# A change to a kernel

A Trainium2 kernel in raw Bass. Each change is traced through the code before it is run; then its result is given, and at the end why.

## The inputs

From the reference program:

~~~python
D_MODEL = 1024
BATCH = 1
SEQ = 512
DEPTH = 2
MEM_LEN = 256
RET_HEADS = 4
RET_DK = 64
RET_DV = 128
RET_CHUNK = 256
MOBA_HEADS = 4
MOBA_DH = 64
MOBA_BLOCK = 256
MOBA_TOPK = 3
MOBA_QCHUNK = 32
MEM_HEADS = 4
MEM_DH = 64
N_GROUPS = 4
EXPERTS_PER_GROUP = 4
N_EXPERTS = N_GROUPS * EXPERTS_PER_GROUP
TOPK_IN_GROUP = 2
EXPERT_FF = 512
EPS = 1e-6
PAD_MULT = 256
RET_QK = RET_HEADS * RET_DK
RET_V = RET_HEADS * RET_DV
MOBA_W = MOBA_HEADS * MOBA_DH
MEM_W = MEM_HEADS * MEM_DH
D_MIX = RET_V + MOBA_W + MEM_W
IN_SPLITS = [RET_QK, RET_QK, RET_V, RET_V, MOBA_W, MOBA_W, MOBA_W, MEM_W]
D_IN = sum(IN_SPLITS)
SPLIT_POINTS = [int(v) for v in np.cumsum(IN_SPLITS)[:-1]]
kernel_name = "hymba_retention_moba_memory_hmoe"
_drawn_inputs = setup_inputs
def setup_inputs(seed: int = 0) -> dict:
    key = jax.random.key(seed)
    ks = jax.random.split(key, 24)
    f32 = jnp.float32
    def nrm(k, shape, fan_in):
        return jax.random.normal(k, shape, f32) * (fan_in ** -0.5)
    def gain(k, shape):
        return 1.0 + 0.02 * jax.random.normal(k, shape, f32)
    return {
        "x": jax.random.normal(ks[0], (BATCH, SEQ, D_MODEL), f32),
        "mem": jax.random.normal(ks[1], (BATCH, MEM_LEN, D_MODEL), f32),
        "norm1_g": gain(ks[2], (DEPTH, D_MODEL)),
        "w_in": nrm(ks[3], (DEPTH, D_MODEL, D_IN), D_MODEL),
        "ret_norm_g": gain(ks[4], (DEPTH, RET_HEADS, RET_DV)),
        "moba_qn_g": gain(ks[5], (DEPTH, MOBA_DH)),
        "moba_kn_g": gain(ks[6], (DEPTH, MOBA_DH)),
        "mem_norm_g": gain(ks[7], (DEPTH, D_MODEL)),
        "w_mem_kv": nrm(ks[8], (DEPTH, D_MODEL, 2 * MEM_W), D_MODEL),
        "mem_qn_g": gain(ks[9], (DEPTH, MEM_DH)),
        "mem_kn_g": gain(ks[10], (DEPTH, MEM_DH)),
        "w_out": nrm(ks[11], (DEPTH, D_MIX, D_MODEL), D_MIX),
        "norm2_g": gain(ks[12], (DEPTH, D_MODEL)),
        "w_router_grp": nrm(ks[13], (DEPTH, D_MODEL, N_GROUPS), D_MODEL),
        "b_router_grp": 0.01 * jax.random.normal(ks[14], (DEPTH, N_GROUPS), f32),
        "w_router_exp": nrm(ks[15], (DEPTH, D_MODEL, N_EXPERTS), D_MODEL),
        "b_router_exp": 0.01 * jax.random.normal(ks[16], (DEPTH, N_EXPERTS), f32),
        "w_exp_gate": nrm(ks[17], (DEPTH, N_EXPERTS, D_MODEL, EXPERT_FF), D_MODEL),
        "w_exp_up": nrm(ks[18], (DEPTH, N_EXPERTS, D_MODEL, EXPERT_FF), D_MODEL),
        "w_exp_down": nrm(ks[19], (DEPTH, N_EXPERTS, EXPERT_FF, D_MODEL), EXPERT_FF),
    }
def setup_inputs(seed=0):
    import zlib
    import numpy as np
    out = dict(_drawn_inputs(seed))
    spreads = {}
    factors = {'moba_qn_g': 4.79,
     'moba_kn_g': 4.806,
     'mem_norm_g': 5.296,
     'mem_qn_g': 7.809,
     'mem_kn_g': 8.0,
     'b_router_exp': 3.018,
     'ret_norm_g': 2.91}
    for name, (base, spread) in spreads.items():
        noise = np.random.default_rng([zlib.crc32(name.encode()), seed]).standard_normal(out[name].shape)
        drawn = base * np.exp(spread * noise) if base else spread * noise
        out[name] = __import__('jax').numpy.asarray(drawn.astype(out[name].dtype))
    for name, factor in factors.items():
        out[name] = (out[name] * factor).astype(out[name].dtype)
    return out
~~~

## The kernel

This version passes the check below. Parts that the changes do not touch are left out, as marked.

~~~python
import concourse.bass as bass
from concourse import mybir
from contextlib import ExitStack
DEPTH, SEQ, D, MEM = 2, 512, 1024, 256
D_IN, E_N, FF = 2560, 16, 512
NT = SEQ // 128
KT = D // 128
FT = FF // 128
H, DH = 4, 64
CH = 512
NS, NW = 8, 4
NX = 6
U_MEM, U_PROJ, U_OUT = 4, 20, 8
U_ATT = U_MEM + U_PROJ + U_OUT
U_E = 12
U_PASS = U_E * E_N
U_FIRST = 8
PAIRS = (E_N - 2) // 2
# ... lines 19 to 26 left out
EMPTY = 1048576.0
VALS = 4
# ... lines 29 to 37 left out
def build(nc, a, out):
# ... lines 39 to 42 left out
    with ctx:
        def sb(name, shape, dt=f32, scope=ctx):
            return scope.enter_context(nc.sbuf_tensor(name, shape, dt))
# ... lines 46 to 54 left out
        early = sb("early", [128, NS, D])
# ... lines 56 to 73 left out
        g_cols = sb("g_cols", [128, 2, DEPTH, KT])
# ... lines 75 to 92 left out
        prod = sb("prod", [128, NT, 16])
        td = sb("td", [128, NT])
        te = sb("te", [128, NT])
        wtok = sb("wtok", [128, 2, NT])
        enum = sb("enum", [128, 2, NT])
        one_e = sb("one_e", [128, 2, NT, 16])
# ... lines 99 to 101 left out
        pos = sb("pos", [128, 2, NT])
# ... lines 103 to 106 left out
        slots = sb("slots", [128, 129])
# ... lines 108 to 111 left out
        slot_pair = sb("slot_pair", [128, E_N], i32)
        slot_n = sb("slot_n", [128, 2, E_N])
# ... lines 114 to 118 left out
        ident = const("ident")
# ... lines 120 to 125 left out
        with ExitStack() as part:
            pq = {c: sb(f"proj{c}", [128, NT, CH], scope=part) for c in (0, 1, 4, 3)}
            pq[2] = pq[3]
            hd = sb("hd", [128, 3, 2, SEQ], scope=part)
# ... lines 130 to 142 left out
        with ExitStack() as part:
            sb("mT_below", [128, NT, CH], scope=part)
            mT_hi = sb("mT_hi", [128, KT, MEM], f32r, scope=part)
            mT_lo = sb("mT_lo", [128, KT, MEM], f32r, scope=part)
        with ExitStack() as part:
            xg = sb("xg", [128, 2, D], scope=part)
            xgT_hi = sb("xgT_hi", [128, 2, KT, 128], f32r, scope=part)
            xgT_lo = sb("xgT_lo", [128, 2, KT, 128], f32r, scope=part)
            sil = sb("sil", [128, FF], scope=part)
            hid = sb("hid", [128, FF], scope=part)
# ... lines 153 to 158 stand in the diff
        junk = probs[:, 0, :].bitcast(bf16)
        at_slot = [probs[:, q, 0:256].bitcast(bf16).rearrange("p (t c) -> p t c", t=NT) for q in range(2)]
# ... lines 161 to 169 stand in the diff
        sqr = probsT
        rot_a, rot_b = act[:, 2, 512:1024], act[:, 3, 512:1024]
# ... lines 172 to 179 left out
        bank = [ctx.enter_context(nc.psum_tensor(f"bank{i}", [128, 512], f32)) for i in range(8)]
        h2_d = nc.dram_tensor("h2_scratch", (SEQ, D), f32).ap()
        y_d = nc.dram_tensor("pair_rows", (2 * SEQ, D), f32).ap()
        def sem(name):
            return ctx.enter_context(nc.semaphore(name))
        s_const = sem("s_const")
        s_first_c = sem("s_first_c")
        s_cols_t = sem("s_cols_t")
# ... lines 188 to 196 left out
        s_used = sem("s_used")
        s_x = sem("s_x")
# ... lines 199 to 206 left out
        s_wr = sem("s_wr")
        s_h2st = sem("s_h2st")
# ... lines 209 to 215 stand in the diff
        s_act = sem("s_act")
        s_pool = sem("s_pool")
# ... lines 218 to 223 left out
        s_tr = sem("s_tr")
# ... lines 225 to 272 left out
        s_slot = sem("s_slot")
        s_dec = sem("s_dec")
        s_tail = sem("s_tail")
# ... lines 276 to 282 left out
        s_ht = sem("s_ht")
        s_hth = sem("s_hth")
# ... lines 285 to 291 stand in the diff
        class Chain:
            def __init__(self, eng, s):
# ... lines 294 to 300 left out
        def bc(ap, shape):
            return ap.to_broadcast(shape)
        def apart(eng):
            eng.sem_inc(s_apart, 1)
# ... lines 305 to 319 left out
        def make_hi(eng, at, n):
            base, loads, layer = at
            eng.wait_ge(s_stage[n % NS], loads + 16 * (n // NS + 1))
            eng.wait_ge(s_used, base + n + 1)
# ... lines 324 to 329 left out
        def out_hi(eng, at, k):
# ... lines 331 to 333 left out
            eng.activation(wx_hi[:, k, :], stage[:, n % NS, :], ACT.Copy).then_inc(s_hi, 1)
# ... lines 335 to 339 left out
        def ahead_hi(eng, at, n):
            base, loads, aside = at
            eng.wait_ge(s_stage[n % NS], loads + 16)
            eng.wait_ge(s_used, base + n + 1 - NW)
            eng.activation(x_hi[n], stage[:, n % NS, :], ACT.Copy).then_inc(s_hi, 1)
        def expert_hi(eng, at, n):
# ... lines 346 to 352 left out
            eng.wait_ge(s_used, base + (n + 1 if n < NW else n + 1 + NW - NX))
            eng.activation(x_hi[n % NX], src, ACT.Copy).then_inc(s_hi, 1)
        def expert_lo(eng, base, n, aside=False):
            src = early_unit(n) if aside and n in EARLY else stage[:, n % NS, :]
            eng.wait_ge(s_hi, base + n + 1)
            eng.tensor_tensor(x_lo[n % NX], src, x_hi[n % NX].bitcast(f32), ALU.subtract).then_inc(s_lo, 1)
        def make_lo(eng, base, layer, n):
            eng.wait_ge(s_hi, base + n + 1)
            if n < U_MEM + U_PROJ:
                for part_, gain in halves(layer, n):
                    ins = eng.scalar_tensor_tensor(out=w_lo[:, n % NW, part_], in0=stage[:, n % NS, part_], scalar=gain,
                                                   in1=w_hi[:, n % NW, part_].bitcast(f32),
                                                   op0=ALU.mult, op1=ALU.subtract)
            else:
                ins = eng.tensor_tensor(w_lo[:, n % NW, :], stage[:, n % NS, :],
                                        w_hi[:, n % NW, :].bitcast(f32), ALU.subtract)
# ... lines 369 to 376 stand in the diff
            passes = sp.alloc_register("sp_passes")
            sp.reg_mov(passes, 0)
            def load(base, n, src, split=2, aside=False):
# ... lines 380 to 382 left out
                sp.wait_ge(s_lo, base + (n + 1 + NS - former))
                apart(sp)
                dst = stage[:, n % NS, :].rearrange("p (k c) -> p k c", k=split)
                sp.dma_start(dst, src).then_inc(s_stage[n % NS], 16)
            def tiles(w, row, col):
                return w[row:row + 256, col:col + CH].rearrange("(k p) c -> p k c", p=128)
            def load_pass(base0, first):
# ... lines 390 to 405 left out
                    gate_up(base, e, n + 8, 4, aside)
                gate_up(base0, flat[0], 0, 0)
# ... lines 408 to 414 stand in the diff
                for k, (src, split) in enumerate(units):
                    sp.dma_start(early[:, k, :].rearrange("p (k c) -> p k c", k=split), src)\
                        .then_inc(s_early[k], 16)
                def turn(pair, aside):
                    base = sp.snap(base0 + pair * (2 * U_E))
                    for i in range(2):
                        step(base, held(sp, pair * 2 + (flat[0] + i + 1)), U_FIRST + U_E * i, aside)
                turns(sp, turn)
                end = sp.snap(base0 + PAIRS * 2 * U_E)
# ... lines 424 to 426 left out
            sp.dma_start(con[:, 0:N_FIRST], a["const_pack"][:, 0:N_FIRST]).then_inc(s_first_c, 16)
            for which, name in enumerate(("mem_norm_g", "norm1_g")):
                rows_ = slice(DEPTH * KT * which, DEPTH * KT * (which + 1))
                sp.dma_start(g_rows[rows_, :], a[name].rearrange("l (k p) -> (l k) p", p=128)).then_inc(s_first_c, 16)
            sp.wait_ge(s_begun, 1)
            for layer in range(DEPTH):
# ... lines 433 to 438 left out
                if layer == 0:
                    for t in range(NT):
                        sp.dma_start(x[:, t, :], a["x"][0, t * 128:(t + 1) * 128, :]).then_inc(s_xin[t], 16)
                for q, c in enumerate(CHUNKS):
                    for n in range(4):
# ... lines 444 to 449 stand in the diff
                flat[0] = layer * E_N
                load_pass(sp.snap(layer * U_ATT + U_ATT + p * U_PASS), True)
                sp.reg_add(passes, passes, 1)
                sp.wait_ge(s_rounds, layer + 1)
                apart(sp)
                rounds = rounds_of(sp)
                with sp.If(rounds > 1):
                    with sp.Fori(1, rounds) as r:
                        p2 = sp.snap(passes, min_val=1, max_val=NT * DEPTH)
                        load_pass(sp.snap(layer * U_ATT + U_ATT + p2 * U_PASS), False)
# ... lines 460 to 467 stand in the diff
        def _(pool):
            def load_memory():
                pool.dma_start(mem_rows, a["mem"][0].rearrange("(t p) d -> p t d", p=128)).then_inc(s_memx, 16)
            load_memory()
            pool.sem_inc(s_begun, 1)
            pool.memset(gp[:, :, :], NEG).then_inc(s_pad, 1)
            pool.memset(ep[:, :, :], NEG).then_inc(s_pad, 1)
            passes = pool.alloc_register("pool_passes")
# ... lines 476 to 494 stand in the diff
                pool.dma_start(r_bias[:, 0:4], row(a["b_router_grp"])).then_inc(s_small, 16)
                pool.dma_start(r_bias[:, 4:20], row(a["b_router_exp"])).then_inc(s_small, 16)
# ... lines 497 to 508 left out
                pool.wait_ge(s_tr, 12)
# ... lines 510 to 521 left out
                pool.sem_inc(s_rot, 1)
                pool.wait_ge(s_s, 24)
                pool.dma_start(g_ret[:, :], row(a["ret_norm_g"].rearrange("l h v -> l (h v)"))).then_inc(s_gain[3], 16)
                for t in range(2):
                    pool.tensor_tensor(kd[:, t, :].rearrange("p (h c) -> p h c", h=H),
                                       pq[0][:, t, 256:512].rearrange("p (h c) -> p h c", h=H),
                                       bc(kdec[:, t, :].unsqueeze(2), [128, H, DH]), ALU.mult).then_inc(s_kd, 1)
                pool.dma_start(gvec[:, :], row(a["norm2_g"])).then_inc(s_gain[2], 16)
                pool.wait_ge(s_gain[3], layer * 16 + 16)
                for t in range(NT):
                    pool.wait_ge(s_pev, 17 + t)
                    pool.tensor_tensor(pq[2][:, t, :], pq[2][:, t, :], g_ret[:, :], ALU.mult).then_inc(s_gate, 1)
                for t in range(NT):
                    pool.wait_ge(s_h2, t + 1)
# ... lines 536 to 542 stand in the diff
                    def gather(i, col):
                        pool.tensor_copy(tok_now[:, i, :], slot_tok[:, bass.ds(col, 1)]).then_inc(s_last, 1)
                    def gather_dma(i, rows):
                        pool.indirect_dma_start(
                            out=xg[:, i, :], out_offset=None, in_=h2_d,
                            in_offset=bass.IndirectOffsetOnAxis(ap=rows, axis=0),
                            bounds_check=SEQ - 1, oob_is_err=False).then_inc(s_xg[i], 16)
                    def landed(i, count):
# ... lines 551 to 560 stand in the diff
                            in_=ysb[:, i, :], in_offset=None,
                            bounds_check=2 * SEQ - 1, oob_is_err=False).then_inc(s_yst[i], 16)
                    pool.sem_inc(s_yfree, 1)
                    pool.wait_ge(s_memx, p * 16 + 16)
                    apart(pool)
                    with pool.If(r > 0):
                        gather_dma(0, slot_tok[:, 0:1])
                    with pool.Else():
                        pool.dma_start(spare[:, :], a["const_pack"][0:16, 0:2]).then_inc(s_xg[0], 16)
# ... lines 570 to 573 left out
                    with pool.Fori(0, E_N // 2 - 1) as pair:
                        e2 = pool.snap(pair * 2)
                        for i in range(2):
                            pool.wait_ge(s_xgt, e2 + (i + 1))
                            apart(pool)
                            gather(i, pair * 2 + (i + 2))
# ... lines 580 to 599 stand in the diff
            sc.activation(tint[:, :], eps, ACT.Copy, scale=eps)
            sc.wait_ge(s_cols, 1)
            passes = sc.alloc_register("act_passes")
            sc.reg_mov(passes, 0)
            loaded = sc.alloc_register("act_loaded")
            sc.reg_mov(loaded, 0)
# ... lines 606 to 609 left out
            for layer in range(DEPTH):
# ... lines 611 to 616 left out
                    sc.activation(dst, src, ACT.Sqrt, bias=eps, scale=1.0 / n).then_inc(s, 1)
                def bank_hi(j, b, dst):
# ... lines 619 to 625 stand in the diff
                    make_hi(sc, base, n)
                for k in range(4):
                    make_hi(sc, base, 4 + k)
                    for j in (2 * k, 2 * k + 1):
                        bank_hi(4 + j, X_BANK[j],
                                hT_hi[:, 4 * (j % 2):4 * (j % 2) + 4, 128 * k:128 * k + 128])
                sc.wait_ge(s_memx, p * 16 + 16)
# ... lines 633 to 639 stand in the diff
                sc.wait_ge(s_h1, 1)
                for t in range(2):
                    sc.wait_ge(s_used, base[0] + (U_MEM + NW))
                    sc.activation(ck[:, t, 0:256], bank[4 + t][:, 0:256], ACT.Copy, scale=rstd[:, t:t + 1])
                    sc.activation(cv[:, t, :], bank[4 + t][:, 256:512], ACT.Copy, scale=rstd[:, t:t + 1])\
                        .then_inc(s_mkve, 1)
                def evacuate(n, tiles=range(NT)):
                    for t in tiles:
                        if t < NT - 1:
                            sc.wait_ge(s_proj, 3 * n + t + 1)
                        else:
                            sc.wait_ge(s_used, base[0] + (U_MEM + 4 * n + 4 + NW))
# ... lines 652 to 655 left out
                def heads_hi(j, dst):
                    sc.wait_ge(s_tq, j + 1)
                    sc.activation(dst, bank[TURN_BANK[j]][:, :], ACT.Copy).then_inc(s_tqh, 1)
# ... lines 659 to 734 left out
                def x_copy(t, half):
# ... lines 736 to 738 left out
                    sc.activation(xT[t % 2][:, 4 * half:4 * half + 4, :],
                                  bank[half][:, :].rearrange("p (k c) -> p k c", k=4), ACT.Copy).then_inc(s_xc, 1)
# ... lines 741 to 760 left out
                with sc.Fori(0, rounds) as r:
                    p2 = sc.snap(passes, min_val=0, max_val=NT * DEPTH)
                    base_p = sc.snap(layer * U_ATT + U_ATT + p2 * U_PASS), ring(), False
                    sc.sem_inc(s_ye, 1)
# ... lines 765 to 775 left out
                    def hidden_hi(m):
                        sc.wait_ge(s_ht, m)
                        sc.activation(hidT_hi[:, :, :], bank[4][:, :].rearrange("p (k c) -> p k c", k=4),
                                      ACT.Copy).then_inc(s_hth, 1)
                    def silu(i, base, n):
                        sc.wait_ge(s_used, base + (n + NW))
                        sc.activation(sil[:, :], bank[(0, 6)[1 - i]][:, :], ACT.Silu).then_inc(s_sil, 1)
                    def results(m, i, base, n):
                        sc.wait_ge(s_yfree, m)
                        sc.wait_ge(s_used, base + (n + NW))
                        for q in range(2):
                            ins = sc.activation(ysb[:, 1 - i, 512 * q:512 * q + 512], bank[2 + q][:, :], ACT.Copy)
                        ins.then_inc(s_ye, 1)
# ... lines 789 to 816 left out
                    def turn(pair, aside):
                        base_e = sc.snap(base_p[0] + pair * (2 * U_E)), \
                            sc.snap(base_p[1] + (pair * (2 * U_E * per_unit) - passed[0])), aside
                        if aside:
                            for k in range(NS):
                                sc.wait_ge(s_early[k], p2 * 16 + 16)
                            passed[0] = 16
                        for k in range(2):
                            step(held(sc, pair * 2 + (k + 1)), (k + 1) % 2, base_e, U_FIRST + U_E * k)
                    turns(sc, turn)
                    end = sc.snap(base_p[0] + PAIRS * 2 * U_E), \
                        sc.snap(base_p[1] + (PAIRS * 2 * U_E * per_unit - passed[0])), False
                    step(E_N - 1, 1, end, U_FIRST, last=True)
                    silu(0, end[0], U_FIRST + U_E)
                    hidden_hi(E_N)
# ... lines 832 to 861 stand in the diff
                chain = Chain(dv, s_dve)
                iota = const("iota")
                def bank_lo(j, b, dst, hi):
                    dv.wait_ge(s_trh, j + 1)
                    dv.tensor_tensor(dst, bank[b][:, :].rearrange("p (k c) -> p k c", k=4), hi.bitcast(f32),
                                     ALU.subtract).then_inc(s_trl, 1)
                def hT_part(h, j):
                    return h[:, 4 * (j % 2):4 * (j % 2) + 4, 128 * (j // 2):128 * (j // 2) + 128]
                def norm(dst, src, col, s, gain):
                    dv.scalar_tensor_tensor(out=dst, in0=src, scalar=rstd[:, col:col + 1], in1=gain,
                                            op0=ALU.mult, op1=ALU.mult).then_inc(s, 1)
# ... lines 873 to 879 stand in the diff
                    make_lo(dv, base, layer, n)
                def split_x(k):
                    make_lo(dv, base, layer, 4 + k)
# ... lines 883 to 891 stand in the diff
                        split_x(t - 1)
                split_x(NT - 1)
# ... lines 894 to 917 left out
                def heads_lo(j, dst, hi):
                    dv.wait_ge(s_tqh, j + 1)
                    dv.tensor_tensor(dst, bank[TURN_BANK[j]][:, :], hi.bitcast(f32), ALU.subtract).then_inc(s_tqe, 1)
# ... lines 921 to 932 left out
                dv.sem_inc(s_ssq, 1)
# ... lines 934 to 940 left out
                dv.sem_inc(s_qn, 1)
# ... lines 942 to 947 left out
                dv.sem_inc(s_ssq, 1)
# ... lines 949 to 960 left out
                dv.sem_inc(s_qn, 1)
# ... lines 962 to 973 left out
                def tile_out(t):
# ... lines 975 to 978 left out
                    dv.tensor_tensor(act[:, t, 512:1024].rearrange("p (h c) -> p h c", h=8),
                                     bank[3][:, :].rearrange("p (h c) -> p h c", h=8),
                                     bc(rinv[:, t, :].unsqueeze(2), [128, 8, DH]), ALU.mult).then_inc(s_yev, 1)
                for j in range(24):
# ... lines 983 to 986 left out
                    if q < 2:
                        chain(dv.tensor_reduce(mx[:, 0:2], bank[j % 2][:, :].rearrange("p (g c) -> p g c", g=2),
                                               axis=AX.X, op=ALU.max))
                        dv.tensor_scalar(nmx[:, j % 2, :], mx[:, 0:2], -DH ** -0.5, None, ALU.mult).then_inc(s_mx, 1)
# ... lines 991 to 1008 left out
                def ret_squares(c):
                    for t in (2 * c, 2 * c + 1):
                        dv.wait_ge(s_rsq, t + 1)
                        dv.tensor_reduce(ssr[:, 4 * t:4 * t + 4], sqr[:, t % 2, :].rearrange("p (h c) -> p h c", h=H),
                                         axis=AX.X, op=ALU.add).then_inc(s_ssr, 1)
# ... lines 1014 to 1117 left out
                def choose(first, last):
                    dv.tensor_tensor(sel[:, first:last, :], one_e[:, 0, first:last, :], one_e[:, 1, first:last, :],
                                     ALU.add).then_inc(s_sel, 1)
# ... lines 1121 to 1130 left out
                dv.wait_ge(s_lit, layer * (VALS + 1) + VALS + 1)
                for t in range(NT - 1):
# ... lines 1133 to 1136 left out
                    if t == 1:
                        dv.wait_ge(s_g8, 1)
                        dv.tensor_tensor(wg[:, :, :], wr[:, :, :], bc(bank[5][:, 0:KT].unsqueeze(2), [128, KT, 20]),
                                         ALU.mult).then_inc(s_wg, 1)
# ... lines 1141 to 1155 left out
                def mark_slots(q, s):
                    dv.tensor_tensor(at_slot[q], bc(slots[:, 0:128].unsqueeze(1), [128, NT, 128]),
                                     bc(pos[:, q, :].unsqueeze(2), [128, NT, 128]), ALU.is_equal).then_inc(s, 1)
                def read_slots(table, s, done, n, after):
                    v = table.rearrange("p (e c) -> p e c", c=VALS)
                    dv.tensor_reduce(slot_n[:, 0, :], v[:, :, 0:VALS - 1], axis=AX.X, op=ALU.add).then_inc(s, 1)
                    dv.tensor_reduce(slot_n[:, 1, :], v, axis=AX.X, op=ALU.add).then_inc(s, 1)
                    if after is not None:
                        dv.wait_ge(*after)
                    dv.wait_ge(s, n + 1)
                    dv.tensor_scalar(slot_tok[:, :], slot_n[:, 0, :], EMPTY, None, ALU.add).then_inc(done, 1)
                    dv.wait_ge(s, n + 2)
                    dv.tensor_scalar(slot_pair[:, :], slot_n[:, 1, :], EMPTY, None, ALU.add).then_inc(done, 1)
                dv.tensor_tensor(marks[:, :, :, :].rearrange("p q t (e c) -> p (q t) e c", c=VALS),
                                 bc(one_e[:, :, :, :].rearrange("p q t e -> p (q t) e").unsqueeze(3),
                                    [128, 2 * NT, E_N, VALS]),
                                 bc(vals[:, :, :, :].rearrange("p q t c -> p (q t) c").unsqueeze(2),
                                    [128, 2 * NT, E_N, VALS]), ALU.mult).then_inc(s_at, 1)
# ... lines 1174 to 1183 left out
                dv.tensor_scalar(rounds_i[:, :], tmpr[:, 0:1], 1.0, None, ALU.add).then_inc(s_known, 1)
                dv.wait_ge(s_known, 1)
                dv.sem_inc(s_rounds, 1)
# ... lines 1187 to 1205 left out
                with dv.Fori(0, rounds) as r:
                    p2 = dv.snap(passes, min_val=0, max_val=NT * DEPTH)
# ... lines 1208 to 1221 left out
                    def hidden(m, i):
                        dv.wait_ge(s_sil, m)
                        dv.tensor_tensor(hid[:, :], bank[(1, 7)[1 - i]][:, :], sil[:, :], ALU.mult).then_inc(s_hid, 1)
                    def hidden_lo(m):
                        dv.wait_ge(s_hth, m)
                        dv.tensor_tensor(hidT_lo[:, :, :], bank[4][:, :].rearrange("p (k c) -> p k c", k=4),
                                         hidT_hi[:, :, :].bitcast(f32), ALU.subtract).then_inc(s_htl, 1)
# ... lines 1229 to 1239 left out
                    for n in range(NW, U_FIRST + 3):
                        expert_lo(dv, base_p, n)
                    rows_lo(1, 2)
                    for n in range(U_FIRST + 3, U_FIRST + 5):
                        expert_lo(dv, base_p, n)
                    def turn(pair, aside):
# ... lines 1246 to 1252 stand in the diff
                    hidden_lo(E_N)
                    dv.reg_mov(rounds, rounds_of(dv))
                    dv.tensor_scalar(pos[:, :, :], pos[:, :, :], -128.0, None, ALU.add).then_inc(s_tail, 1)
# ... lines 1256 to 1275 stand in the diff
            def three(dst, l_hi, l_lo, r_hi, r_lo, start, stop):
                pe.matmul(dst, l_hi, r_hi, start=start, stop=False)
# ... lines 1278 to 1287 left out
            def rows(src_hi, src_lo, base, n, j, banks, done=None, only=None, split=None):
                tiles = range(len(banks)) if only is None else [only]
                for t in tiles:
                    if t == 0:
                        pe.wait_ge(s_lo, base + n + 1 + NS)
                    if split is not None:
                        pe.wait_ge(s_trl, split[t])
                    ins = group(src_hi, src_lo, n, j, t, banks[t])
                    if t == len(banks) - 1:
                        ins.then_inc(s_used, 1)
                    elif j == 3 and done is not None:
                        ins.then_inc(done, 1)
            def turn(src, b, s, cols=4):
                for q in range(cols):
                    ins = pe.transpose(bank[b][:, 128 * q:128 * q + 128], src(q), ident)
                ins.then_inc(s, 1)
            def idle_work(b, count):
                for _ in range(count):
                    pe.matmul(bank[b][:, 0:128], ident, ident, start=True, stop=True)
            for layer in range(DEPTH):
                p = pe.snap(passes, min_val=0, max_val=NT * DEPTH)
                base = pe.snap(layer * U_ATT + p * U_PASS)
                if layer == 0:
                    idle_work(6, 6)
# ... lines 1312 to 1330 stand in the diff
                        pe.wait_ge(s_mkve, 2)
                    if n >= 2:
                        pe.wait_ge(s_pev, 4 * (n - 1))
                    for j in range(4):
# ... lines 1335 to 1339 left out
                        else:
                            rows(hT_hi, hT_lo, base, 4 + 4 * n + j, j, tuple(range(4 * (n % 2), 4 * (n % 2) + 4)),
                                 done=s_proj)
# ... lines 1343 to 1383 left out
                def scores(j):
# ... lines 1385 to 1388 left out
                    if q < 2:
                        for g in range(2):
                            both, out_ = cq_both[2 * g + q][:, t, :], bank[j % 2][:, 256 * g:256 * g + 256]
# ... lines 1392 to 1399 left out
                def turn_probs(j):
# ... lines 1401 to 1403 left out
                    turn(lambda q: probs[:, j % 2, 128 * q:128 * q + 128], 2, s_pt,
                         cols=4 if j % 6 < 2 else j // 6 + 1)
# ... lines 1406 to 1490 left out
                def out_units(t, n, units):
                    for j in units:
# ... lines 1493 to 1495 left out
                        for kk in range(2):
                            k = 2 * j + kk
                            cols = slice(512 * kk, 512 * kk + 512)
# ... lines 1499 to 1536 left out
                pe.transpose(bank[5][:, 0:KT], g8[:, :], ident[0:KT, 0:KT]).then_inc(s_g8, 1)
# ... lines 1538 to 1588 left out
                def slot_table(table, s, first, done):
# ... lines 1590 to 1594 left out
                    ins.then_inc(done, 1)
                slot_table(bank[6][:, 0:E_N * VALS], s_at, 2, s_tab)
                pe.reg_mov(rounds, 1)
                with pe.Fori(0, rounds) as r:
                    p2 = pe.snap(passes, min_val=0, max_val=NT * DEPTH)
                    base_p = pe.snap(layer * U_ATT + U_ATT + p2 * U_PASS)
                    def turn_rows(i, loaded):
                        pe.wait_ge(s_xg[i], loaded)
# ... lines 1603 to 1606 left out
                    def gate_up(i, base_e, n, first, count):
                        for k8 in range(first, first + count):
# ... lines 1609 to 1615 left out
                            ins.then_inc(s_used, 1)
# ... lines 1617 to 1621 left out
                    def down(m, base_e, n):
                        pe.wait_ge(s_htl, m)
                        pe.wait_ge(s_ye, m)
                        for k in range(FT):
# ... lines 1626 to 1631 left out
                            ins.then_inc(s_used, 1)
                    def step(m, i, base_e, n0, loaded, last=False):
# ... lines 1634 to 1638 left out
                        gate_up(i, base_e, n0 + 8, 4, 1)
                        if not last:
# ... lines 1641 to 1646 stand in the diff
                            ins = pe.transpose(bank[2 + k // 4][:, 128 * (k % 4):128 * (k % 4) + 128],
                                               xg[:, 0, 128 * k:128 * k + 128], ident)
# ... lines 1649 to 1663 left out
                    end = pe.snap(base_p + PAIRS * 2 * U_E)
                    step(E_N - 1, 1, end, U_FIRST, None, last=True)
                    idle_work(5, 6)
                    turn_hidden(E_N)
                    idle_work(5, 6)
                    down(E_N, end, U_FIRST + U_E)
                    pe.wait_ge(s_rounds, layer + 1)
                    apart(pe)
# ... lines 1672 to 1678 stand in the diff
        "w_exp_up", "w_exp_down"]
def _constants():
# ... lines 1681 to 1726 left out
~~~

## The check

Each version is built for the chip and then run in the instruction-level simulator with its race detector on. The run must end, and the outputs must be finite and agree with the reference within bounds. A version can fail by a data race, a semaphore race, a deadlock, NaN or inf, wrong values, a read of memory that it has not written, or a refusal by the build. The simulator fills memory that was never written with NaN and refuses most reads of bytes that still belong to an earlier tile.

## Change 1, to the kernel above

~~~diff
--- before.py
+++ after.py
@@ -153,6 +153,10 @@
             hidT_hi = sb("hidT_hi", [128, FT, 128], f32r, scope=part)
             hidT_lo = sb("hidT_lo", [128, FT, 128], f32r, scope=part)
             ysb = sb("ysb", [128, 2, D], scope=part)
+            own_lo = sb("own_lo", [128, D], f32r, scope=part)
+            tok_at = sb("tok_at", [128, SEQ], f32r, scope=part)
+            sb("probs_kept", [128, 2, 512], scope=part)
+            own_hi = sb("own_hi", [128, D], f32r, scope=part)
         x_hi = [w_hi[:, k, :] for k in range(NW)] + [more_hi[:, k, :] for k in range(NX - NW)]
         x_lo = [w_lo[:, k, :] for k in range(NW)] + [more_lo[:, k, :] for k in range(NX - NW)]
         ck = probsT
@@ -161,9 +165,11 @@
         own_rows = ckT[:, :, :].rearrange("p g c -> p (g c)").rearrange("p (t c) -> p t c", t=NT)
         mem_rows = pq[0][:, :, :].rearrange("p (t a) c -> p t (a c)", t=2)
         g_rows = early[0:2 * DEPTH * KT, 0, 0:128]
-        y_rows = [act[:, q, :] for q in range(4)] + \
-            [pq[3][:, 2 * q:2 * q + 2, :].rearrange("p a c -> p (a c)") for q in range(2)] + \
-            [hd[:, q, :, :].rearrange("p g c -> p (g c)") for q in (1, 2)]
+        y_rows = [early[:, q, :] for q in range(2 * NT)]
+        tiny = prod[:, :, :].rearrange("p t c -> p (t c)")
+        in_pass, w_own, w_pair = (tiny[:, 8 * i:8 * i + 8].rearrange("p (q t) -> p q t", q=2) for i in range(3))
+        w_last = tiny[:, 24:24 + NT]
+        LAST_BANK = ((0, 1), (2, 3), (0, 1), (2, 3))
         xT = [hd[:, 2, :, :].rearrange("p g c -> p (g c)").rearrange("p (k c) -> p k c", k=KT),
               probsT[:, :, :].rearrange("p a c -> p (a c)").rearrange("p (k c) -> p k c", k=KT)]
         sq = act[:, 2, 0:512]
@@ -209,7 +215,14 @@
         s_xg = [sem(f"s_xg{i}") for i in range(2)]
         s_yst = [sem(f"s_yst{i}") for i in range(2)]
         s_yg = [sem(f"s_yg{i}") for i in range(8)]
+        s_cmb = sem("s_cmb")
+        s_fill = sem("s_fill")
+        s_own_hi = sem("s_own_hi")
+        s_own_lo = sem("s_own_lo")
+        s_direct = sem("s_direct")
+        s_xd = sem("s_xd")
         s_first = sem("s_first")
+        s_share = sem("s_share")
         s_cb = sem("s_cb")
         s_known = sem("s_known")
         s_dve = sem("s_dve")
@@ -285,7 +298,6 @@
         s_htl = sem("s_htl")
         s_ye = sem("s_ye")
         s_yfree = sem("s_yfree")
-        s_cmb = sem("s_cmb")
         s_pair = sem("s_pair")
         s_last = sem("s_last")
         block = ctx.enter_context(nc.Block())
@@ -369,8 +381,9 @@
             ins.then_inc(s_lo, 1)
         def rounds_of(eng):
             return eng.value_load(rounds_i[0:1, 0:1], min_val=1, max_val=NT)
-        def meet(eng, p):
+        def arrive(eng):
             eng.sem_inc(s_arrive, 1)
+        def depart(eng, p):
             eng.wait_ge(s_go, p + 1)
         @block.sync
         def _(sp):
@@ -408,7 +421,9 @@
                 gate_up(base0, flat[0], 4, 4)
                 if first:
                     sp.wait_ge(s_used, base0 + NW)
-                    apart(sp)
+                else:
+                    sp.wait_ge(s_xd, sp.snap(passes, min_val=1, max_val=NT * DEPTH) * NT + NT)
+                apart(sp)
                 e = flat[0] + (2 * TURN_E + 1)
                 units = [(down_unit(e - 1, k), 1) for k in (1, 2, 3)] + \
                     [(gate_up_unit(e, k), 2) for k in (4, 5, 6, 7)] + [(gate_up_unit(e + 1, 0), 2)]
@@ -444,6 +459,9 @@
                         load(base, U_MEM + 4 * q + n, of(a["w_in"], 256 * n, CH * c))
                     if layer == q == 0:
                         sp.dma_start(con[:, N_FIRST:], a["const_pack"][:, N_FIRST:N_LIVE]).then_inc(s_const, 16)
+                if layer == 0:
+                    for q in range(2 * NT):
+                        sp.dma_start(y_d[128 * q:128 * q + 128, :], a["const_pack"][:, 0:D]).then_inc(s_fill, 16)
                 for q in range(2):
                     for n in range(4):
                         load(base, U_MEM + U_PROJ + 4 * q + n, of(a["w_out"], 256 * n, CH * q))
@@ -460,8 +478,10 @@
                         sp.reg_add(passes, passes, 1)
                 with sp.Else():
                     sp.nop()
+            done = sp.snap(passes, min_val=1, max_val=NT * DEPTH)
             for t in range(NT):
-                sp.wait_ge(s_x, 16 * DEPTH + 4 * (t + 1))
+                sp.wait_ge(s_xd, done * NT + (t + 1))
+                apart(sp)
                 sp.dma_start(out[0, t * 128:(t + 1) * 128, :], x[:, t, :]).then_inc(s_out, 16)
             sp.wait_ge(s_out, 16 * NT)
         @block.gpsimd
@@ -476,19 +496,10 @@
             pool.reg_mov(passes, 0)
             rounds = pool.alloc_register("pool_rounds")
             pool.dma_start(spare[:, :], a["const_pack"][0:16, 0:2]).then_inc(s_yst[1], 16)
-            def load_results():
-                for t in range(2):
-                    pool.wait_ge(s_yst[t], pool.snap(passes, min_val=1, max_val=NT * DEPTH) * 128 + 16 * t)
-                apart(pool)
-                for q in range(2 * NT):
-                    r0 = SEQ * (q % 2) + 128 * (q // 2)
-                    pool.dma_start(y_rows[q], y_d[r0:r0 + 128, :]).then_inc(s_yg[q], 16)
             for layer in range(DEPTH):
                 chain = Chain(pool, s_pool)
                 def row(w):
                     return w[bass.ds(layer, 1), :].rearrange("o n -> (o n)").partition_broadcast(128)
-                if layer > 0:
-                    load_results()
                 pool.wait_ge(s_const, 16)
                 for i, name in enumerate(("moba_qn_g", "moba_kn_g", "mem_qn_g", "mem_kn_g")):
                     pool.dma_start(g_head[:, i, :], row(a[name])).then_inc(s_small, 16)
@@ -536,7 +547,9 @@
                     pool.dma_start(h2_d[t * 128:(t + 1) * 128, :], act[:, t, :]).then_inc(s_h2st, 16)
                 pool.wait_ge(s_h2st, layer * 64 + 64)
                 apart(pool)
-                pool.wait_ge(s_slot, 1)
+                pool.wait_ge(s_slot, 2)
+                if layer == 0:
+                    pool.wait_ge(s_fill, 16 * 2 * NT)
                 pool.reg_mov(rounds, 1)
                 with pool.Fori(0, rounds) as r:
                     p = pool.snap(passes, min_val=0, max_val=NT * DEPTH)
@@ -551,10 +564,10 @@
                         pool.wait_ge(s_yst[i], count)
                         pool.sem_inc(s_yfree, 1)
                     def scatter(i, e2, col):
-                        pool.wait_ge(s_ye, e2 + (i + 2))
-                        apart(pool)
                         pool.tensor_copy(pair_now[:, i, :], slot_pair[:, bass.ds(col, 1)]).then_inc(s_pair, 1)
                         pool.wait_ge(s_pair, e2 + (i + 1))
+                        apart(pool)
+                        pool.wait_ge(s_ye, e2 + (i + 2))
                         apart(pool)
                         pool.indirect_dma_start(
                             out=y_d, out_offset=bass.IndirectOffsetOnAxis(ap=pair_now[:, i, :], axis=0),
@@ -580,20 +593,23 @@
                             pool.wait_ge(s_last, e2 + (i + 1))
                             apart(pool)
                             gather_dma(i, tok_now[:, i, :])
-                            landed(1 - i, p * 128 + pair * 16 + 16)
+                            landed(1 - i, p * (128, 112)[1 - i] + pair * 16 + 16)
                             scatter(i, e2, pair * 2 + i)
-                    landed(1, p * 128 + 8 * E_N)
                     scatter(0, E_N - 2, E_N - 2)
+                    pool.wait_ge(s_yst[1], p * 112 + 8 * E_N)
+                    apart(pool)
+                    pool.wait_ge(s_yst[0], p * 128 + 8 * E_N)
+                    apart(pool)
+                    for q in range(2 * NT):
+                        r0 = SEQ * (q % 2) + 128 * (q // 2)
+                        pool.dma_start(y_rows[q], y_d[r0:r0 + 128, :]).then_inc(s_yg[q], 16)
                     pool.wait_ge(s_xgt, E_N)
                     load_memory()
-                    pool.wait_ge(s_yst[0], p * 128 + 8 * E_N)
-                    scatter(1, E_N - 2, E_N - 1)
                     pool.wait_ge(s_arrive, p * 3 + 3)
                     apart(pool)
                     pool.sem_clear(range(s_first.num, s_last.num + 1))
                     pool.sem_inc(s_go, 1)
                     pool.reg_add(passes, passes, 1)
-            load_results()
         @block.scalar
         def _(sc):
             sc.wait_ge(s_first_c, 48)
@@ -619,7 +635,7 @@
                     sc.wait_ge(s_tr, j + 1)
                     sc.activation(dst, bank[b][:, :].rearrange("p (k c) -> p k c", k=4), ACT.Copy).then_inc(s_trh, 1)
                 for j in range(4):
-                    bank_hi(j, j, mT_hi[:, 4 * (j // 2):4 * (j // 2) + 4, 128 * (j % 2):128 * (j % 2) + 128])
+                    bank_hi(j, 4 + j, mT_hi[:, 4 * (j // 2):4 * (j // 2) + 4, 128 * (j % 2):128 * (j % 2) + 128])
                     if j < 2:
                         make_hi(sc, base, j)
                 for n in range(2, 4):
@@ -633,7 +649,11 @@
                 apart(sc)
                 for t in range(2):
                     squares(mem_rows[:, t, :], t)
-                sc.wait_ge(s_x, layer * 16 + 16)
+                if layer == 0:
+                    sc.wait_ge(s_x, 16)
+                else:
+                    sc.wait_ge(s_xd, p * NT + NT)
+                apart(sc)
                 for t in range(NT):
                     squares(x[:, t, :], 2 + t)
                 root(rstd[:, 0:6], ss[:, 0:6], D, s_std)
@@ -832,30 +852,27 @@
                     sc.wait_ge(s_rounds, layer + 1)
                     apart(sc)
                     sc.reg_mov(rounds, rounds_of(sc))
-                    results(E_N, 0, end[0], U_FIRST + U_E + FT)
-                    sc.wait_ge(s_ye, E_N + 1)
-                    meet(sc, p2)
+                    sc.wait_ge(s_ye, E_N)
+                    arrive(sc)
+                    sc.wait_ge(s_used, end[0] + (U_FIRST + U_E + FT + NW))
+                    apart(sc)
+                    for q in range(2):
+                        sc.activation(own_hi[:, 512 * q:512 * q + 512], bank[2 + q][:, :], ACT.Copy).then_inc(s_own_hi, 1)
+                    depart(sc, p2)
                     sc.reg_add(loaded, loaded, (U_PASS - NS) * per_unit)
                     sc.reg_add(passes, passes, 1)
         @block.vector
         def _(dv):
             dv.sem_inc(s_lo, NS)
+            dv.sem_inc(s_xd, NT)
             dv.wait_ge(s_cols_t, 1)
-            dv.tensor_copy(g_cols[:, :, :, :].rearrange("p w l k -> p (w l k)"), bank[7][:, 0:2 * DEPTH * KT])\
+            dv.tensor_copy(g_cols[:, :, :, :].rearrange("p w l k -> p (w l k)"), bank[0][:, 0:2 * DEPTH * KT])\
                 .then_inc(s_cols, 1)
             dv.wait_ge(s_pad, 2)
             dv.wait_ge(s_cols, 1)
             passes = dv.alloc_register("dve_passes")
             dv.reg_mov(passes, 0)
             rounds = dv.alloc_register("dve_rounds")
-            def combine(loaded, t):
-                for q in (2 * t, 2 * t + 1):
-                    dv.wait_ge(s_yg[q], loaded)
-                    dv.scalar_tensor_tensor(out=x[:, t, :], in0=y_rows[q], scalar=wtok[:, q % 2, t:t + 1],
-                                            in1=x[:, t, :], op0=ALU.mult, op1=ALU.add).then_inc(s_cmb, 1)
-                    dv.wait_ge(s_cmb, q + 1)
-                    if q % 2:
-                        dv.sem_inc(s_x, 4)
             for layer in range(DEPTH):
                 p = dv.snap(passes, min_val=0, max_val=NT * DEPTH)
                 base = dv.snap(layer * U_ATT + p * U_PASS)
@@ -873,7 +890,7 @@
                 def mT_part(h, j):
                     return h[:, 4 * (j // 2):4 * (j // 2) + 4, 128 * (j % 2):128 * (j % 2) + 128]
                 for j in range(4):
-                    bank_lo(j, j, mT_part(mT_lo, j), mT_part(mT_hi, j))
+                    bank_lo(j, 4 + j, mT_part(mT_lo, j), mT_part(mT_hi, j))
                     if j < 2:
                         make_lo(dv, base, layer, j)
                 for n in range(2, 4):
@@ -883,9 +900,7 @@
                     for j in (2 * k, 2 * k + 1):
                         bank_lo(4 + j, X_BANK[j], hT_part(hT_lo, j), hT_part(hT_hi, j))
                 for t in range(NT):
-                    if layer > 0:
-                        combine(layer * 16, t)
-                    else:
+                    if layer == 0:
                         dv.wait_ge(s_xin[t], 16)
                         dv.sem_inc(s_x, 4)
                     if t:
@@ -1246,7 +1261,33 @@
                         base_e = dv.snap(base_p + pair * (2 * U_E))
                         for k in range(2):
                             step(held(dv, pair * 2 + (k + 1)), (k + 1) % 2, base_e, U_FIRST + U_E * k, aside=aside)
+                    def shares():
+                        one_last = one_e[:, :, :, E_N - 1]
+                        dv.tensor_tensor(w_own, wtok[:, :, :], one_last, ALU.mult).then_inc(s_share, 1)
+                        dv.tensor_scalar(in_pass, pos[:, :, :], 0.0, None, ALU.is_ge).then_inc(s_share, 1)
+                        dv.wait_ge(s_share, 2)
+                        dv.tensor_tensor(w_pair, wtok[:, :, :], w_own, ALU.subtract).then_inc(s_share, 1)
+                        dv.scalar_tensor_tensor(out=in_pass, in0=pos[:, :, :], scalar=128.0, in1=in_pass,
+                                                op0=ALU.is_lt, op1=ALU.mult).then_inc(s_share, 1)
+                        dv.tensor_tensor(w_last, w_own[:, 0, :], w_own[:, 1, :], ALU.add).then_inc(s_share, 1)
+                        dv.wait_ge(s_share, 4)
+                        dv.tensor_tensor(w_pair, w_pair, in_pass, ALU.mult).then_inc(s_share, 1)
+                        for t in range(NT):
+                            dv.scalar_tensor_tensor(out=tok_at[:, 128 * t:128 * t + 128], in0=slots[:, 0:128],
+                                                    scalar=128.0 * t - EMPTY,
+                                                    in1=bc(slot_n[:, 0, E_N - 1:E_N], [128, 128]),
+                                                    op0=ALU.add, op1=ALU.is_equal).then_inc(s_share, 1)
+                        dv.wait_ge(s_share, 10)
+                    def combine(q):
+                        t = q // 2
+                        dv.wait_ge(s_yg[q], p2 * 16 + 16)
+                        apart(dv)
+                        dv.scalar_tensor_tensor(out=x[:, t, :], in0=y_rows[q], scalar=w_pair[:, q % 2, t:t + 1],
+                                                in1=x[:, t, :], op0=ALU.mult, op1=ALU.add).then_inc(s_cmb, 1)
+                        dv.wait_ge(s_cmb, p2 * 8 + (q + 1))
+                        apart(dv)
                     turns(dv, turn)
+                    shares()
                     end = dv.snap(base_p + PAIRS * 2 * U_E)
                     step(E_N - 1, 1, end, U_FIRST, last=True)
                     hidden(E_N, 0)
@@ -1256,20 +1297,37 @@
                     dv.wait_ge(s_tail, 1)
                     for q in range(2):
                         mark_slots(q, s_tail_at)
+                    for q in range(6):
+                        combine(q)
+                    for q in range(2):
+                        dv.wait_ge(s_own_hi, p2 * 2 + (q + 1))
+                        apart(dv)
+                        cols = slice(512 * q, 512 * q + 512)
+                        dv.tensor_tensor(own_lo[:, cols], bank[2 + q][:, :], own_hi[:, cols].bitcast(f32),
+                                         ALU.subtract).then_inc(s_own_lo, 1)
                     dv.wait_ge(s_tail_tab, 1)
-                    read_slots(bank[5][:, 0:E_N * VALS], s_tail, s_tail, 1, (s_pair, E_N))
+                    read_slots(bank[5][:, 0:E_N * VALS], s_tail, s_tail, 1, (s_pair, E_N - 1))
                     dv.wait_ge(s_tail, 5)
                     dv.wait_ge(s_htl, E_N)
-                    meet(dv, p2)
+                    arrive(dv)
+                    for q in range(6, 8):
+                        combine(q)
+                    for t in range(NT):
+                        dv.wait_ge(s_direct, p2 * 4 + (t + 1))
+                        apart(dv)
+                        for half in range(2):
+                            v = x[:, t, 512 * half:512 * half + 512]
+                            ins = dv.scalar_tensor_tensor(out=v, in0=bank[LAST_BANK[t][half]][:, :],
+                                                          scalar=w_last[:, t:t + 1], in1=v, op0=ALU.mult, op1=ALU.add)
+                        ins.then_inc(s_xd, 1)
+                    depart(dv, p2)
                     dv.reg_add(passes, passes, 1)
-            for t in range(NT):
-                combine(16 * DEPTH, t)
         @block.tensor
         def _(pe):
             pe.sem_inc(s_used, NW)
             pe.wait_ge(s_first_c, 48)
             n_rows = 2 * DEPTH * KT
-            pe.transpose(bank[7][:, 0:n_rows], g_rows, ident[0:n_rows, 0:n_rows]).then_inc(s_cols_t, 1)
+            pe.transpose(bank[0][:, 0:n_rows], g_rows, ident[0:n_rows, 0:n_rows]).then_inc(s_cols_t, 1)
             passes = pe.alloc_register("pe_passes")
             pe.reg_mov(passes, 0)
             rounds = pe.alloc_register("pe_rounds")
@@ -1312,19 +1370,23 @@
                 pe.wait_ge(s_memx, p * 16 + 16)
                 apart(pe)
                 for j in range(4):
-                    turn(lambda q: mem_rows[:, j % 2, 512 * (j // 2) + 128 * q:512 * (j // 2) + 128 * q + 128], j, s_tr)
+                    turn(lambda q: mem_rows[:, j % 2, 512 * (j // 2) + 128 * q:512 * (j // 2) + 128 * q + 128], 4 + j, s_tr)
                 for t in range(2):
                     rows(mT_hi, mT_lo, base, 0, 0, (4, 5), only=t, split=(1, 2))
                 def turn_in(k):
-                    pe.wait_ge(s_x, layer * 16 + 4 * (k + 1))
+                    if layer == 0:
+                        pe.wait_ge(s_x, 4 * (k + 1))
+                    elif k < 2:
+                        pe.wait_ge(s_xd, p * NT + (NT if k else 1))
+                        apart(pe)
                     for j in (2 * k, 2 * k + 1):
                         if j >= 4:
                             pe.wait_ge(s_trl, 4 + (j - 3 if j < 6 else j - 1))
                         turn(lambda q: x[:, k, 512 * (j % 2) + 128 * q:512 * (j % 2) + 128 * q + 128], X_BANK[j], s_tr)
                 for k in range(3):
-                    if k == 1:
+                    rows(mT_hi, mT_lo, base, k + 1, k + 1, (4, 5))
+                    if k == 0:
                         pe.wait_ge(s_trl, 4)
-                    rows(mT_hi, mT_lo, base, k + 1, k + 1, (4, 5))
                     turn_in(k)
                 def project(n):
                     if n == 1:
@@ -1641,6 +1703,8 @@
                             turn_rows(1 - i, loaded)
                         gate_up(i, base_e, n0 + 9, 5, 3)
                     with pe.If(r > 0):
+                        pe.wait_ge(s_xd, p2 * NT + NT)
+                        apart(pe)
                         pe.wait_ge(s_xg[0], p2 * 128 + 16)
                         apart(pe)
                         for k in range(KT):
@@ -1672,7 +1736,25 @@
                     pe.reg_mov(rounds, rounds_of(pe))
                     slot_table(bank[5][:, 0:E_N * VALS], s_tail_at, 1, s_tail_tab)
                     pe.wait_ge(s_used, end + (U_FIRST + U_E + FT + NW))
-                    meet(pe, p2)
+                    arrive(pe)
+                    def direct(t, half):
+                        cols = slice(512 * half, 512 * half + 512)
+                        out_ = bank[LAST_BANK[t][half]][:, :]
+                        pe.matmul(out_, tok_at[:, 128 * t:128 * t + 128], own_hi[:, cols], start=True, stop=False)
+                        return pe.matmul(out_, tok_at[:, 128 * t:128 * t + 128], own_lo[:, cols], start=False, stop=True)
+                    for half in range(2):
+                        pe.wait_ge(s_own_lo, p2 * 2 + (half + 1))
+                        apart(pe)
+                        for t in range(2):
+                            ins = direct(t, half)
+                            if half:
+                                ins.then_inc(s_direct, 1)
+                    for t in range(2, NT):
+                        pe.wait_ge(s_xd, p2 * NT + (NT + t - 1))
+                        apart(pe)
+                        direct(t, 0)
+                        direct(t, 1).then_inc(s_direct, 1)
+                    depart(pe, p2)
                     pe.reg_add(passes, passes, 1)
 _INS = ["x", "mem", "norm1_g", "w_in", "ret_norm_g", "moba_qn_g", "moba_kn_g", "mem_norm_g", "w_mem_kv", "mem_qn_g",
         "mem_kn_g", "w_out", "norm2_g", "w_router_grp", "b_router_grp", "w_router_exp", "b_router_exp", "w_exp_gate",
~~~

### Trace

**1. The diff, in order.**
- Scope: own_lo, tok_at, probs_kept and own_hi follow ysb.
- y_rows becomes early[:, 0..7]. tiny, four small weight views, lies over prod. LAST_BANK uses banks 0 to 3.
- Semaphores: s_cmb, s_fill, s_own_hi, s_own_lo, s_direct and s_xd stand before s_first. s_share stands after it.
- meet splits into arrive and depart.
- sp: a new s_xd wait before the early loads, eight fills of y_d, and output gated by s_xd.
- pool: s_slot 2, s_fill 128, scatter reordered, expert 15 no longer scattered, y_d read back in every pass.
- ACT: memory banks become 4+j, own_hi replaces results(16), and the x wait changes.
- DVE: g_cols from bank 0, shares, combine, own_lo, and a direct add into x.
- PE: banks 4 to 7 for memory, turn_in waits, direct matmuls.

**2. Layout.** xg, xgT_hi and xgT_lo take 8 KiB each, sil, hid, hidT_hi and hidT_lo take 2 KiB each, and ysb takes 8, ending at 40 KiB. Then own_lo is 40–44, tok_at 44–46, the unnamed tile 46–50, own_hi 50–54. In the attention scope pq takes 32 KiB and hd 12, to 44, so own_lo lies over hd[:, 2], which served xT[0] in the router, finished by then. What stands from 44 on is left out. The unnamed tile plainly steps over probs, which at_slot uses in the pass. The scope's total cannot be formed.

**3. Scatter counts.** s_yst[1] starts at 16 from the spare load and gains 7·16 = 112 per pass; s_yst[0] gains 8·16 = 128. `landed(1 - i, p * (128, 112)[1 - i] + pair * 16 + 16)`: for i=0 this is s_yst[1] ≥ 112p+16 at pair 0, met by the spare load. At pair 3 it is 64 = 16+3·16. For i=1 it is s_yst[0] ≥ 128p+16, the scatter just issued. The final waits, 112p+128 and 128p+128, are the exact full sums. s_pair reaches 14+1 = 15, and read_slots now wants E_N-1 = 15.

**4. Does the earlier copy overwrite pair_now while a DMA reads it?** scatter(0) of pair k follows landed(0) of pair k-1. scatter(1) of pair k follows landed(1) in pair k, which covers scatter(1) of k-1. The final scatter(0) follows landed(0) of pair 6. Both sides are free. Reading slot_pair earlier is matched by s_slot 2, since read_slots increments `done` once for slot_tok and once for slot_pair. The call itself is left out.

**5. s_yfree and s_ye.** s_yfree is 1 plus 14 landed calls, 15, and results(15) asks for 15. s_ye starts at 1 and reaches 16 there. scatter(0, 14) asks 16, down(16) asks 16, and ACT's `s_ye, E_N` asks 16. No wait lacks an increment.

**6. early as the landing place.** Pool writes it after s_ye 16. ACT made that after s_used, and PE after s_lo, so the aside reads of early are behind it. The sp refill in a later round waits s_xd ≥ passes·4+4. s_xd starts at 4 and gains 4 per pass, so all combines are done. For the first pass of layer 1 sp waits s_used base0+4, and PE reached that only after turn_in(1) had waited s_xd p·4+4. Closed both ways.

**7. y_d contents.** Rows of expert 15 are never scattered; would 0·NaN arise? The fill writes all 1024 rows from const_pack, and pool waits 8·16 = 128 before any scatter. Whether const_pack has 1024 columns and finite values lies in left-out lines. Rows from older passes are finite and weigh zero through w_pair. The next pass's scatter into y_d follows the s_yg reads: combine, s_xd, PE's wait (r>0, or turn_in), ACT, s_ye.

**8. shares.** Increments: w_own 1, in_pass 2, wait 2, w_pair 3, in_pass 4, w_last 5, wait 4, w_pair 6, tok_at 7 to 10, wait 10. Operands agree at [128,2,4] and the views fit in prod's 64 columns. pos is still the pass's own, because the -128 step comes later. tok_at compares slot+128t-1048576 with slot_n of expert 15, which is token-1048576 by the later +EMPTY. These integers are exact in fp32. The partition is the slot, the column the token, so tok_at serves as lhsT. An empty slot has slot_n 0 and matches nothing.

**9. Could empty slots put NaN into the direct matmul?** The gather skips out-of-range rows, so own_hi holds an MLP of old xg rows. xg lies over pq[0], which projections and memory rows have filled, and later over earlier experts' rows. All are finite, so zero times them is zero.

**10. Banks.** ACT copies bank 2 and then 3. DVE reads bank q+2 after s_own_hi 2·p2+q+1, thus never beside ACT. PE writes banks 0 and 2 after s_own_lo +1, and 1 and 3 after +2. The Trainium skill's PSUM page makes any two engines on one bank and quadrant a collision. DVE reads banks 0 and 1 after s_direct +1, while PE is on bank 3. Tiles 2 and 3 reuse banks after s_xd p2·4+5 and +6, which mark tiles 0 and 1 as added. Each bank has one engine at a time.

**11. Work past arrive against sem_clear.** After arrive, ACT waits on s_used, DVE on s_yg, s_cmb and s_direct, and PE on s_own_lo and s_xd. All are outside s_first..s_last and scaled by p2. s_share is cleared only after DVE's wait for 10. DVE arrives after combine(5), whose loads pool issued before waiting s_arrive, so no cycle forms. PE's table and down(16) come before its arrive.

**12. own_hi reuse.** ACT may enter the next pass while PE still runs direct, but it writes own_hi only after s_used of that pass's end, which PE increments after direct. tok_at and own_lo are rewritten by DVE after it waited all four s_direct counts.

**13. Layer 1 start.** Memory transposes go to banks 4 to 7, whose last readers (hidden_lo, read_slots, silu, hidden) precede arrive. Rows of unit 0 write bank 4 after s_trl 1 and bank 5 after s_trl 2. X_BANK is not printed. Its first two entries earlier had no wait against memory banks 0 to 3 and cannot be the accumulators 4 and 5, so they are 6 and 7; the s_trl 4 wait now precedes them. turn_in(0) reads x tile 0 at s_xd 4p+1, and turn_in(1) waits 4p+4, covering banks 0 to 3 and all x. g_cols in bank 0 is copied long before its next write.

**14. x and the output.** combine(0) in a later round reads x that DVE wrote before: PE's r>0 wait on s_xd carries that completion through the experts back to DVE, whose hidden work precedes combine. Each combine waits s_cmb 8·p2+q+1 before the next. sp waits done·4+t+1, where done counts all passes. Layer 1 no longer increments s_x; its printed waiters are switched to s_xd.

**15. Weighing.** No fault follows from printed lines. The riskiest new access is the direct matmul into banks 2 and 3 while they are being evacuated, closed by `pe.wait_ge(s_own_lo, p2 * 2 + (half + 1))`. The remaining risk lies in const_pack's width, the hidden attention tiles and the semaphore total. The forecast is a pass.

Verdict before the run: it passes the check (chance of passing: 80 in 100).

### Result

The version passed the check. It also gave the right result on a Trainium2 chip.

## Why change 1 passed

A near version failed with a data race:

~~~text
RaceCondition: Single-core race (core 0)
READ(slot_pair) without proper synchronization with prior op WRITE(slot_pair) which is DVE instruction #391, but this READ is only synchronized with DVE instructions through #390.
Prior Instruction I-6604 : DVE TensorScalarPtr wait:S[s_dec]>=2 out=[dt.int32@slot_pair_set:[[16, 128], [1, 16]]] in=[dt.float32@slot_n_set+16:[[32, 128], [1, 16]], 1048576] op0=AluOpType.add reverse0=False op1=AluOpType.bypass reverse1=False apply_transpose=False is_tensor_scalar_addr=False is_scalar_tensor_tensor=False is_tensor_tensor_scan=False negate_second_output=False  update:S[s_slot]++1
[cut]
~~~

From that version to this one:

~~~diff
--- before.py
+++ after.py
@@ -548,5 +548,5 @@
                 pool.wait_ge(s_h2st, layer * 64 + 64)
                 apart(pool)
-                pool.wait_ge(s_slot, 1)
+                pool.wait_ge(s_slot, 2)
                 if layer == 0:
                     pool.wait_ge(s_fill, 16 * 2 * NT)
~~~

The most fragile spot is the reordered `scatter`. Its `tensor_copy` from `slot_pair` used to follow `pool.wait_ge(s_ye, e2 + (i + 2))`. That wait implied, through PE and ACT, that DVE work issued after `read_slots` had finished. The change moves the wait below the copy, so only the wait before the loop covers the first read.

`read_slots` increments `done` twice: first with `slot_tok`, then with `slot_pair`. `pool.wait_ge(s_slot, 2)` therefore covers both. In later rounds DVE passes `s_tail` 5 before `arrive`, and Pool waits for `s_arrive` before it goes on.

The near version waits for 1. The message says that the READ of `slot_pair` is synchronized only through DVE #390, while the writer is #391, which waits for `s_dec` 2 and updates `s_slot`. #390 is likely the `slot_tok` write. The reader is not named; it is likely the copy in `scatter(0, ...)` of the first pair.

The deciding rule comes from the code and the message: where no other wait or explicit drain covers the write that is read, a wait on its semaphore must reach the count of its increment. The Trainium skill's overview adds that the engines run in parallel and synchronize only through semaphores.

The trace in hindsight. The forecast was right. Step 4 decided it: "Reading slot_pair earlier is matched by s_slot 2". It named the moved read and both `done` increments. It did not say that the old `s_ye` wait had protected the read, nor treat later rounds, which `s_tail` 5 and `s_arrive` close.

One premise in step 13 is false. It says that the first two entries of `X_BANK` earlier had no wait against memory banks 0 to 3, but `rows` of unit 0 with `split=(1, 2)` waited `s_trl` 1 and 2 before `turn_in(0)`, which covered banks 0 and 1. So that argument alone does not give banks 6 and 7. Recounted: `s_yst[1]` is 16 + 7·16 = 128 after the first pass, `s_pair` 15, `s_share` 10.

Steps 2, 4, 7 and 13 rested on left-out lines or inference: the tiles beyond 44 KiB, the `read_slots` call, the contents of `const_pack`, and `X_BANK`. The pass settles the checker's side of these and the semaphore total, and the chip run gave the right result too. Step 15 ranked the direct matmul as riskiest; no run tests its `s_own_lo` wait.

To carry over. When a read moves above a wait, find which earlier write that wait also covered. Then check that the remaining wait counts up to the increment on that very write, especially where one semaphore counts several writes in turn.
